# A change to a kernel

A Trainium2 kernel in raw Bass. Each change is traced through the code before it is run; then its result is given, and at the end why.

## The inputs

From the reference program:

~~~python
D_MODEL = 1024
BATCH = 1
SEQ = 1024
DEPTH = 1
DEC_BATCH = 8
DEC_SEQ = 16
PAST_LEN = 256
CHUNK = 64
MIX_WIDTH = D_MODEL
POOL_WIDTH = MIX_WIDTH // 2
POOL_GROUPS = 4
POOL_GROUP_DIM = POOL_WIDTH // POOL_GROUPS
POOL_WINDOWS = (2, 4, 8, 16)
POOL_HIST = max(POOL_WINDOWS) - 1
GMLP_WIDTH = MIX_WIDTH - POOL_WIDTH
GMLP_HEADS = 4
GMLP_HEAD_DIM = GMLP_WIDTH // GMLP_HEADS
GMLP_CHUNK = 128
PEER_HEADS = 8
PEER_NKEYS = 128
PEER_EXPERTS = PEER_NKEYS * PEER_NKEYS
PEER_TOPK = 16
PEER_DKEY = 256
PEER_DHALF = PEER_DKEY // 2
PEER_BLOCK = 256
N_MOD = 6
EPS = 1e-6
kernel_name = "hybrid_pool_gmlp_peer_stream_step"
_drawn_inputs = setup_inputs
def setup_inputs(seed: int = 0) -> dict:
    key = jax.random.key(seed)
    ks = jax.random.split(key, 24)
    f32 = jnp.float32
    nrm = lambda k, shape, s: (jax.random.normal(k, shape, f32) * s).astype(f32)
    D = D_MODEL
    return {
        "x_prompt": nrm(ks[0], (BATCH, SEQ, D), 1.0),
        "x_sample": nrm(ks[1], (DEC_BATCH, DEC_SEQ, D), 1.0),
        "cache_pool": nrm(ks[2], (DEPTH, DEC_BATCH, POOL_HIST, POOL_WIDTH), 1.0),
        "c_prompt": nrm(ks[3], (BATCH, D), 1.0),
        "c_sample": nrm(ks[4], (DEC_BATCH, D), 1.0),
        "w_ada": nrm(ks[5], (DEPTH, D, N_MOD * D), 0.5 * D ** -0.5),
        "b_ada": nrm(ks[6], (DEPTH, N_MOD * D), 0.01),
        "g_norm1": 1.0 + nrm(ks[7], (DEPTH, D), 0.02),
        "w_in": nrm(ks[8], (DEPTH, D, POOL_WIDTH + 2 * GMLP_WIDTH), D ** -0.5),
        "pool_w": nrm(ks[9], (DEPTH, POOL_GROUPS, POOL_GROUP_DIM, POOL_GROUP_DIM), POOL_GROUP_DIM ** -0.5),
        "pool_scale": 1.0 + nrm(ks[10], (DEPTH, POOL_WIDTH), 0.02),
        "gmlp_norm_g": 1.0 + nrm(ks[11], (DEPTH, GMLP_WIDTH), 0.02),
        "gmlp_ws": nrm(ks[12], (DEPTH, GMLP_HEADS, GMLP_CHUNK, GMLP_CHUNK), GMLP_CHUNK ** -0.5),
        "gmlp_bs": nrm(ks[13], (DEPTH, GMLP_HEADS, GMLP_CHUNK), 0.02),
        "w_out": nrm(ks[14], (DEPTH, MIX_WIDTH, D), MIX_WIDTH ** -0.5),
        "g_norm2": 1.0 + nrm(ks[15], (DEPTH, D), 0.02),
        "peer_wq": nrm(ks[16], (DEPTH, D, PEER_HEADS * PEER_DKEY), D ** -0.5),
        "peer_keys": nrm(ks[17], (DEPTH, PEER_HEADS, 2, PEER_NKEYS, PEER_DHALF), PEER_DHALF ** -0.5),
        "peer_u": nrm(ks[18], (DEPTH, PEER_EXPERTS, D), D ** -0.5),
        "peer_v": nrm(ks[19], (DEPTH, PEER_EXPERTS, D), PEER_HEADS ** -0.5),
        "g_final": 1.0 + nrm(ks[20], (D,), 0.02),
    }
def setup_inputs(seed=0):
    import zlib
    import numpy as np
    out = dict(_drawn_inputs(seed))
    spreads = {}
    factors = {'b_ada': 4.083,
     'g_norm1': 2.884,
     'pool_scale': 8.0,
     'gmlp_norm_g': 7.663,
     'gmlp_bs': 22.408,
     'g_norm2': 24.644,
     'g_final': 8.916}
    for name, (base, spread) in spreads.items():
        noise = np.random.default_rng([zlib.crc32(name.encode()), seed]).standard_normal(out[name].shape)
        drawn = base * np.exp(spread * noise) if base else spread * noise
        out[name] = __import__('jax').numpy.asarray(drawn.astype(out[name].dtype))
    for name, factor in factors.items():
        out[name] = (out[name] * factor).astype(out[name].dtype)
    return out
~~~

## The kernel

This version passes the check below. Parts that the changes do not touch are left out, as marked.

~~~python
import concourse.bass as bass
from concourse import mybir
from contextlib import ExitStack
F32 = mybir.dt.float32
F32R = mybir.dt.float32r
BF16 = mybir.dt.bfloat16
U32 = mybir.dt.uint32
ALU = mybir.AluOpType
ACT = mybir.ActivationFunctionType
AX = mybir.AxisListType
P = 128
D = 1024
# ... lines 13 to 15 left out
TILES = 9
PICKED = 4
MIXED = PICKED - 1
DENSE = TILES - PICKED
# ... lines 20 to 23 left out
HEADS = 8
TOPK = 16
NKEYS = 128
BLOCK = 64
BLOCKS = DENSE * P // BLOCK
BATCH = 8
# ... lines 30 to 35 left out
class Order:
    def __init__(self, eng, sem):
        self.eng, self.sem, self.base, self.n = eng, sem, 0, 0
# ... lines 39 to 43 left out
    def settle(self):
        self.eng.wait_ge(self.sem, self.base + self.n)
# ... lines 46 to 55 left out
def expert_memory(shared):
    ff = shared[:, 0:DENSE * D].rearrange("p (t d) -> p t d", t=DENSE)
    u0, u1, row = (shared[:, (DENSE + n) * D:(DENSE + n + 1) * D] for n in range(3))
    rows = [shared[:, (DENSE + 3 + n) * D:(DENSE + 4 + n) * D] for n in range(4)]
    return ff, [u0, u1], row, rows
def wait(eng, sem, value):
    if not isinstance(value, int) or value > 0:
        eng.wait_ge(sem, value)
# ... lines 64 to 68 left out
    S = sems(nc, "mod", "c_in ident bias norm_g silu cT_ps cT w0 w1 w2 rows_ps rows scaled stored w_in")
# ... lines 70 to 146 left out
class Tile:
    def __init__(self, j, offset=0):
        self.j, self.offset = j, offset
        self.n = j * 2 + offset
        self.half = j + offset // 2
        self.s = offset % 2
        known = isinstance(j, int)
# ... lines 154 to 157 left out
def mixing(nc, ctx, x_prompt, x_sample, cache_pool, pool_w, pool_scale, gmlp_g, gmlp_ws, gmlp_bs, w_out, wq,
           ident_in, bands_in, shared, mod_rows, x1_rows, h2_rows, h2T_tiles, pool_prompt_out, pool_sample_out,
           v_sample_out):
    S = sems(nc, "mix", "passed consts early mods_in mods_sample w_out_in x0 x1 r0 r1 ws_ps ws_sb wm bs_rep zero "
                             "sumsq mean rstd h_scaled h hT_ps hT z_ps zp zu zv v_squared v_summed vmean vrstd "
                             "v_scaled vn diff diffT pool pool_mixed gmlp_ps s_biased gmlp_mixed mix mix_read "
                             "x1_ready sumsq2 mean2 rstd2 h2_scaled h2 h2T_ps h2T x1_out0 x1_out1 h2_out h2T_out outs wq")
# ... lines 165 to 167 left out
    with ExitStack() as mem:
# ... lines 169 to 203 left out
        h2 = sbuf(nc, mem, "h2", [P, D])
# ... lines 205 to 214 left out
        def periods(eng, period):
            period(Tile(0, 0))
            period(Tile(0, 1))
            with eng.Fori(1, 3) as j:
                period(Tile(j, 0))
                period(Tile(j, 1))
            for t in range(6, TILES):
                period(Tile(3, t - 6))
        @block.sync
        def _(sp):
            def src(t):
                if t.sample:
                    return x_sample.rearrange("b t d -> (b t) d")
                return x_prompt[0, bass.ds(t.n * P, P), :]
# ... lines 229 to 263 left out
            def period(t):
                if not (t.last or t.after(1).last):
                    load_x(t.after(2))
                if not (t.first or t.last):
                    load_residual(t.after(1))
            periods(sp, period)
# ... lines 270 to 283 left out
        def _(pool):
# ... lines 285 to 293 left out
            def store_x1(t):
                pool.wait_ge(S.h2, t.n + 1)
                pool.sem_inc(S.passed, 1)
                pool.dma_start(x1_rows[bass.ds(t.n, 1), :, :].rearrange("a p d -> p (a d)"), x1[t.s][:, :])\
                    .then_inc(x1_stored[t.s], 16)
            def store_h2(t):
                pool.sem_inc(S.passed, 1)
                pool.dma_start(h2_rows[bass.ds(t.n, 1), :, :].rearrange("a p d -> p (a d)"), h2[:, :])\
# ... lines 302 to 305 left out
            def store_h2T(t):
                pool.wait_ge(S.h2T, t.n * 2 + 2)
                pool.sem_inc(S.passed, 1)
                pool.dma_start(h2T_tiles[bass.ds(t.n, 1), :, :].rearrange("a p d -> p (a d)"),
                               h2T[:, :, :].rearrange("p k t -> p (k t)")).then_inc(S.h2T_out, 16)
            def period(t):
                if not t.first:
                    root_x1(t.after(-1))
                if not (t.last or t.after(1).last):
                    root(t.after(2))
                if not t.first:
                    store_x1(t.after(-1))
                    store_h2(t.after(-1))
                    store_h2T(t.after(-1))
                if not t.last:
                    head_roots(t.after(1))
# ... lines 322 to 327 left out
            periods(pool, period)
# ... lines 329 to 337 left out
        def _(act):
# ... lines 339 to 348 left out
            def copy_hT(t):
                act.wait_ge(S.hT_ps, t.n + 1)
                wait(act, S.z_ps, t.n * 3)
                for half in (slice(0, 4), slice(4, 8)):
                    nc.scalar.activation(hT[:, half, :], t_ps[:, half, :], ACT.Copy).then_inc(S.hT, 1)
            def copy_h2T(t):
                act.wait_ge(S.h2T_ps, t.n + 1)
                wait(act, S.h2T_out, t.n * 16)
                for half in (slice(0, 4), slice(4, 8)):
                    nc.scalar.activation(h2T[:, half, :], t_ps[:, half, :], ACT.Copy).then_inc(S.h2T, 1)
            def take_p(t):
                act.wait_ge(S.z_ps, t.n * 3 + 1)
                nc.scalar.activation(p[t.s][:, :], z_ps[:, 0, :], ACT.Copy).then_inc(S.zp, 1)
# ... lines 362 to 370 left out
            def period(t):
                if not t.last:
                    copy_hT(t.after(1))
                if not t.first:
                    square_x1(t.after(-1))
                act.wait_ge(S.diff, t.n + 1)
                nc.scalar.activation(diffT[:, :, :], diff_ps[:, :, :], ACT.Copy).then_inc(S.diffT, 1)
                if not (t.last or t.after(1).last):
                    square_x(t.after(2))
                if not t.last:
                    take_p(t.after(1))
                    take_u(t.after(1))
                if not t.first:
                    copy_h2T(t.after(-1))
                if not t.last:
                    take_v(t.after(1))
# ... lines 387 to 392 left out
            periods(act, period)
# ... lines 394 to 396 left out
        def _(dve):
# ... lines 398 to 412 left out
            def norm_x1(t):
# ... lines 414 to 417 left out
                nc.vector.scalar_tensor_tensor(out=h2[:, :], in0=x1[t.s][:, :], scalar=rstd2[:, :],
# ... lines 419 to 421 left out
                nc.vector.tensor_tensor(h2[:, :], h2[:, :], mods[:, kind, SHIFT2, :], ALU.add).then_inc(S.h2, 1)
# ... lines 423 to 455 left out
            def period(t):
                if not t.first:
                    add_mix(t.after(-1))
                mix_gmlp(t)
                if not t.first:
                    mean_x1(t.after(-1))
                mix_pool(t)
                if not t.first:
                    norm_x1(t.after(-1))
                if not (t.last or t.after(1).last):
                    norm_x(t.after(2))
                if not t.last:
                    norm_v(t.after(1))
# ... lines 469 to 484 left out
            periods(dve, period)
# ... lines 486 to 489 left out
        def _(pe):
            def transpose_h(t):
                pe.wait_ge(S.h, t.n + 1)
                if not (isinstance(t.n, int) and t.n < 3):
# ... lines 494 to 541 left out
            def transpose_h2(t):
                pe.wait_ge(S.h2, t.n + 1)
# ... lines 544 to 549 left out
                for k in range(KD):
                    last = nc.tensor.transpose(t_ps[:, k, :], h2[:, k * P:(k + 1) * P], ident[:, :])
# ... lines 552 to 560 left out
            def period(t):
                if not t.last:
                    transpose_h(t.after(1))
                difference(t)
                mix_tokens(t)
                if not t.last:
                    project(t.after(1), 0)
                mix_channels(t)
                if not t.last:
                    project(t.after(1), 1)
                if not t.first:
                    transpose_h2(t.after(-1))
                if not t.last:
                    project(t.after(1), 2)
                project_out(t)
# ... lines 576 to 587 left out
            periods(pe, period)
            transpose_h2(Tile(0, TILES - 1))
def routing(nc, ctx, wq, keys, u_table, v_table, ident_in, shared, h2_rows, h2T_tiles, gate_blocks, picks):
    S = sems(nc, "route", "passed consts wq experts_in iota h2 keys_ps keysT q_ps q qT_ps qT scores "
                               "scores_used shifted exp gate_ready keyed slotsT_ps slotsT left_hot left "
                               "right_hot right place_ps placed out0 out1 best_key key_wide first_keyed dve expert picked row_in used "
# ... lines 594 to 598 left out
    with ExitStack() as mem:
# ... lines 600 to 621 left out
        slots = sbuf(nc, mem, "slots", [P, 3, HEADS, TOPK])
# ... lines 623 to 633 left out
        x_ps = psum(nc, mem, "x_ps", [P, 4, P])
        place_ps = psum(nc, mem, "place_ps", [P, 2, 4, NKEYS])
        stored = [S.out0, S.out1]
        ids, idsT, gatesT, acts = picks
        fetched = dense[0][:, :, :].rearrange("p (n i) j -> p n (i j)", n=8)
        token_row = dense[1][:, 0:D // BLOCK, :].rearrange("p i j -> p (i j)")
        row_loaded = [S.u0, S.u1, S.u2, S.u3, S.u4, S.u5, S.u6, S.u7]
        SLOTS = HEADS * TOPK
        BATCHES = P // BATCH
        key4 = best_key[:, :, :].rearrange("p (h s) k -> p h s k", s=2)
# ... lines 644 to 663 stand in the diff
                .then_inc(S.consts, 16)
            sp.dma_start(ident[:, :], ident_in).then_inc(S.consts, 16)
            sp.dma_start(h2T[:, :, :].rearrange("p k t -> p (k t)"), h2T_tiles[0, :, :]).then_inc(S.h2, 16)
            sp.dma_start(token_row, h2_rows[0, :, :]).then_inc(S.row_in, 16)
            sp.dma_start(wq_sb[3], wq[:, 3 * HALF:4 * HALF].rearrange("(k p) n -> p k n", p=P)).then_inc(S.wq, 16)
# ... lines 669 to 693 stand in the diff
        @block.gpsimd
        def _(pool):
            pool.iota(iota_rank[:, :, :], pattern=[[1, TOPK], [0, TOPK]], base=0, channel_multiplier=0,
                      allow_small_or_imprecise_dtypes=True).then_inc(S.iota, 1)
            pool.iota(iota_keys[:, :, :], pattern=[[1, NKEYS], [0, BATCH]], base=0, channel_multiplier=0,
                      allow_small_or_imprecise_dtypes=True).then_inc(S.iota, 1)
            def fetch(slot):
                if slot >= 8:
                    pool.wait_ge(S.used, slot - 7)
                pool.indirect_dma_start(
                    out=fetched[:, slot % 8, :], out_offset=None, in_=u_table,
# ... lines 705 to 711 stand in the diff
                    pool.wait_ge(S.right_hot, d * BATCHES + b + 1)
                    nc.gpsimd.tensor_tensor(
                        right[b % 2][:, :, :], right_hot[b % 2][:, :, :].rearrange("p i t -> p t i"),
                        gateT[:, b * BATCH:(b + 1) * BATCH].rearrange("p (t o) -> p t o", o=1)
                        .to_broadcast([P, BATCH, NKEYS]), ALU.mult).then_inc(S.right, 1)
            def period(choose, done, prepare):
                indexed, placed = split(done)
                if placed is not None:
                    place(placed)
# ... lines 721 to 727 stand in the diff
            act.wait_ge(S.keys_ps, 1)
            nc.scalar.activation(keysT[:, :, :], s_ps[:, :, :], ACT.Copy).then_inc(S.keysT, 1)
            def take_q(t, b):
                n = t * 4 + b
                act.wait_ge(S.q_ps, n + 1)
                wait(act, S.qT_ps, n)
                nc.scalar.activation(q[:, :, :].rearrange("p a c -> p (a c)"), q_ps[:, :], ACT.Copy).then_inc(S.q, 1)
            def take_qT(t, b):
                act.wait_ge(S.qT_ps, t * 4 + b + 1)
                wait(act, S.scores, t * 4)
                nc.scalar.activation(qT[:, b * 4:b * 4 + 4, :], x_ps[:, :, :], ACT.Copy).then_inc(S.qT, 1)
            def take_slots(t):
                act.wait_ge(S.slotsT_ps, t + 1)
                nc.scalar.activation(keyT[:, :, :], x_ps[:, 0:2, :], ACT.Copy).then_inc(S.slotsT, 1)
# ... lines 742 to 752 stand in the diff
                if s:
                    act.wait_ge(S.first_keyed, t + 1)
                else:
                    wait(act, S.keyed, t)
                nc.scalar.activation(key_wide[:, :, :, :],
                                     key4[:, :, s, :].rearrange("p h (a o) -> p h a o", o=1)
                                     .to_broadcast([P, HEADS, TOPK, TOPK]), ACT.Copy).then_inc(S.key_wide, 1)
            def left_rows(d, b):
                act.wait_ge(S.left_hot, d * BATCHES + b + 1)
                wait_for_placed(act, d, b)
                nc.scalar.activation(left[b % 2][:, :, :], left_hot[b % 2][:, :, :].rearrange("p i t -> p t i"),
                                     ACT.Copy).then_inc(S.left, 1)
            def take_gates(d, b):
                half = b * 2 // BATCHES
                if b * 2 % BATCHES == 0:
                    wait(act, stored[half], d * 16)
                for g in range(2):
                    act.wait_ge(S.place_ps, (d * BATCHES + b) * 2 + g + 1)
                    at = b * BATCH % BLOCK + g * 4
                    nc.scalar.activation(dense[half][:, :, at:at + 4].rearrange("p i t -> p t i"),
                                         place_ps[:, g, :, :], ACT.Copy).then_inc(S.placed, 1)
            def period(choose, done, prepare):
                indexed, placed = split(done)
                if prepare is not None:
                    take_q(prepare, 0)
                if indexed is not None:
                    take_index(indexed)
                if placed is not None:
                    take_slots(placed)
                if prepare is not None:
                    take_qT(prepare, 0)
# ... lines 784 to 792 stand in the diff
                        take_qT(prepare, b // 4 + 1)
                    if choose is not None and b == 6:
                        widen_keys(choose, 0)
                    if choose is not None and b == 12:
                        act.wait_ge(S.shifted, choose + 1)
                        nc.scalar.activation(soft[:, :, :], soft[:, :, :], ACT.Exp).then_inc(S.exp, 1)
# ... lines 799 to 809 stand in the diff
            PER_TILE = 139
            dve.wait_ge(S.iota, 2)
            dve.wait_ge(S.keysT, 1)
            best4 = best[:, :, :].rearrange("p (h s) k -> p h s k", s=2)
            sums = work[:, 0:HEADS * SUMS].rearrange("p (h n) -> p h n", h=HEADS)
# ... lines 815 to 842 left out
            def best_pairs(t, rows):
# ... lines 844 to 854 left out
                for n, part in enumerate((low, high)):
# ... lines 856 to 865 left out
                    if part is low:
# ... lines 867 to 871 left out
            def chosen_ranks(t, rows):
# ... lines 873 to 913 left out
                    own.then(nc.vector.tensor_tensor(hit[:, :, 0:n, :], hit[:, :, 0:n, :], hit[:, :, n:2 * n, :],
                                                     ALU.add))
                nc.vector.tensor_tensor(slots[:, 0:2, :, :].rearrange("p s h k -> p (s h) k"), hit[:, :, 0, :],
                                        hit[:, :, 1, :], ALU.add).then_inc(S.keyed, 1)
            def expert_ids(t):
# ... lines 919 to 926 stand in the diff
                nc.vector.tensor_tensor_reduce(out=fetched[:, slot % 8, :], in0=fetched[:, slot % 8, :], in1=token_row,
                                               scale=1.0, scalar=0.0, op0=ALU.mult, op1=ALU.add,
                                               accum_out=acts[:, slot:slot + 1]).then_inc(S.used, 1)
            def softmax(t):
                dve.wait_ge(S.exp, t + 1)
                own.then(nc.vector.tensor_reduce(total[:, :], soft[:, :, :], AX.X, ALU.add))
                own.then(nc.vector.reciprocal(total[:, :], total[:, :]))
                nc.vector.tensor_tensor(slots[:, 2, :, :], soft[:, :, :],
# ... lines 935 to 937 left out
            def hot_rows(d, b):
                keys_iota = iota_keys[:, :, :]
                def key(n):
                    return keyT[:, n, b * BATCH:(b + 1) * BATCH].rearrange("p (o t) -> p o t", o=1)\
                        .to_broadcast([P, NKEYS, BATCH])
                wait(dve, S.right, d * BATCHES + max(b - 1, 0))
                nc.vector.tensor_tensor(right_hot[b % 2][:, :, :], key(1), keys_iota, ALU.is_equal)\
                    .then_inc(S.right_hot, 1)
                wait(dve, S.left, d * BATCHES + max(b - 1, 0))
                nc.vector.tensor_tensor(left_hot[b % 2][:, :, :], key(0), keys_iota, ALU.is_equal)\
                    .then_inc(S.left_hot, 1)
            def period(choose, done, prepare):
                indexed, placed = split(done)
                def rows(b):
# ... lines 952 to 963 stand in the diff
                    best_pairs(choose, rows)
                    chosen_ranks(choose, rows)
                    if picks_rows(choose):
                        expert_ids(choose)
                    softmax(choose)
# ... lines 969 to 975 stand in the diff
            for n in range(HP):
                last = nc.tensor.transpose(s_ps[:, n, :], work[:, n * P:(n + 1) * P], ident[:, :])
            last.then_inc(S.keys_ps, 1)
            def product(t, b, steps=range(KD)):
# ... lines 980 to 986 stand in the diff
                    last = nc.tensor.matmul(q_ps[:, :], h2T[:, k, :], wq_sb[b][:, k, :],
                                            start=k == 0, stop=k == KD - 1)
                if KD - 1 in steps:
                    last.then_inc(S.q_ps, 1)
            def turn(t, b):
                pe.wait_ge(S.q, t * 4 + b + 1)
                wait(pe, S.qT, t * 4 + b)
                for n in range(4):
                    last = nc.tensor.transpose(x_ps[:, n, :], q[:, n, :], ident[:, :])
                last.then_inc(S.qT_ps, 1)
            def scores(t, b):
                pe.wait_ge(S.qT, t * 4 + b + 1)
                if b == 0:
                    wait(pe, S.scores_used, t)
                for n in range(b * 4, b * 4 + 4):
                    last = nc.tensor.matmul(s_ps[:, n, :], qT[:, n, :], keysT[:, n, :], start=True, stop=True)
# ... lines 1003 to 1009 stand in the diff
                    last = nc.tensor.transpose(x_ps[:, n, :], slots[:, n, :, :].rearrange("p h k -> p (h k)"),
                                               ident[:, :])
                last.then_inc(S.slotsT_ps, 1)
            def place(d, b):
                n = d * BATCHES + b
                pe.wait_ge(S.left, n + 1)
                pe.wait_ge(S.right, n + 1)
                for g in range(2):
                    pe.wait_ge(S.placed, n * 2 + g + 1)
                    for j in range(4):
                        last = nc.tensor.matmul(place_ps[:, g, j, :], right[b % 2][:, g * 4 + j, :],
                                                left[b % 2][:, g * 4 + j, :], start=True, stop=True)
                    last.then_inc(S.place_ps, 1)
            def period(choose, done, prepare):
                indexed, placed = split(done)
                if prepare is not None:
                    product(prepare, 0)
                if done is not None:
                    turn_slots(done)
                if prepare is not None:
                    product(prepare, 1, range(0, 5))
                    if done is not None:
                        pe.wait_ge(S.slotsT, done * 2 + 2)
                    turn(prepare, 0)
# ... lines 1034 to 1040 stand in the diff
                        if b in (0, 4, 8):
                            turn(prepare, b // 4 + 1)
                        if b in range(9, 13):
                            scores(prepare, b - 9)
            pe.wait_ge(S.keysT, 1)
            for b in range(4):
                product(0, b, range(0, 2))
                if b:
                    turn(0, b - 1)
                product(0, b, range(2, KD))
                if b:
# ... lines 1052 to 1058 stand in the diff
        whole = [[sbuf(nc, again, n.format("all"), [P, width])[:, :] for n in row] for row in names]
    rest = [[sbuf(nc, mem, n.format("lo"), [P, width], F32R)[:, :] for n in row] for row in names]
    return whole, rest
def experts(nc, ctx, u_table, v_table, g_final, ident_in, shared, mod_rows, x1_rows, h2_rows, sums_rows, gate_blocks,
            picks, y_prompt, y_sample):
    S = sems(nc, "exp", "passed consts zero h_hi h_lo u0 u1 gates0 gates1 v00 v01 v10 v11 uT_ps uT_hi uT_lo act_ps gelu "
                             "m m_hi m_lo v_hi0 v_hi1 v_lo0 v_lo1 y_ps y_free g_last gate2_0 gate2_1 "
                             "x1_0 x1_1 x1_2 x1_3 weighted summed "
                             "sumsq mean rstd final stored column row_in row0 row1 row2 row3 used quad0 quad1 "
# ... lines 1068 to 1071 left out
    TOKENS = DENSE * P
    GROUPS_A = 2
    GROUP = TOKENS // GROUPS_A
    OUTPUTS = 2 * DENSE
    RING = 2
    SEGMENT = PAIRS // PICKED
    PER_PAIR = P // SEGMENT
    DOTS = (PICKED - 1) * P
    ROWS = DOTS + P
    MIXED_PAIRS = MIXED * SEGMENT
    with ExitStack() as mem:
        ff, u, token_row, rows = expert_memory(shared)
        ids, idsT, gatesT, acts = picks
# ... lines 1085 to 1102 left out
        h_raw = [ff[:, t, :] for t in range(DENSE)]
# ... lines 1104 to 1109 left out
        def total(t):
            if t >= PICKED:
                return ff[:, t - PICKED, :]
# ... lines 1113 to 1127 left out
        def pairs(eng, pair):
            for s in range(PICKED):
                pair(s * SEGMENT, 0, s * SEGMENT // 2, s, opens=s)
                looped = SEGMENT // 2 - 1 - int(s == PICKED - 1)
                with eng.Fori(0, looped) as i:
# ... lines 1133 to 1137 left out
        def _(sp):
            for loaded in (S.u0, S.u1, S.row_in):
                sp.sem_inc(loaded, 16)
            sp.dma_start(ident[:, :], ident_in).then_inc(S.consts, 16)
            def load_u(e, s):
                wait(sp, S.uT_ps, e)
                sp.dma_start(u[s], u_table[bass.ds(e * P, P), :]).then_inc(u_loaded[s], 16)
            def load_v(c, parity, j):
                sp.dma_start(v_all[j][parity], v_table[bass.ds((c * 2 + j) * P, P), :])\
                    .then_inc(v_loaded[j][parity], 16)
            def load_gates(c, parity):
                sp.dma_start(gates[parity][:, :, :, :],
                             gate_blocks[:, :, bass.ds(c * 2, 2), :].rearrange("n p i j -> p n (i j)"))\
                    .then_inc(gates_loaded[parity], 16)
            def store(t):
                if t < PROMPT_TILES:
                    dst = y_prompt[0, t * P:(t + 1) * P, :]
                else:
                    dst = y_sample.rearrange("b t d -> (b t) d")
                sp.dma_start(dst, total(t)).then_inc(S.stored, 16)
            def pair(c, parity, half, s, opens=None):
                last = isinstance(c, int) and c == PAIRS - 1
                if opens is not None and 1 <= opens < PICKED - 1:
                    sp.wait_ge(S.used, opens * P)
                    sp.dma_start(token_row, h2_rows[opens + 1, :, :]).then_inc(S.row_in, 16)
                if not last:
                    load_u(c * 2 + 3, 1)
# ... lines 1165 to 1167 left out
                if not last:
                    wait(sp, S.m, c * 2 * GROUPS_A)
                    load_gates(c + 1, 1 - parity)
                if not (isinstance(c, int) and c >= PAIRS - 2):
                    load_u(c * 2 + 4, 0)
                if not last:
# ... lines 1174 to 1183 stand in the diff
            x1_loaded = [S.x1_0, S.x1_1, S.x1_2, S.x1_3]
            sp.wait_ge(S.mixed1, MIXED_PAIRS)
            sp.dma_start(g_last, g_final.partition_broadcast(P)).then_inc(S.g_last, 16)
            sp.dma_start(gate2[0], mod_rows[0, GATE2, :].partition_broadcast(P)).then_inc(S.gate2_0, 16)
            for b in range(STREAMS):
                sp.dma_start(gate2[1][b * STEP:(b + 1) * STEP, :], mod_rows[1 + b, GATE2, :].partition_broadcast(STEP))\
                    .then_inc(S.gate2_1, 16)
            sp.wait_ge(S.sums_out, 16 * MIXED)
            for t in range(MIXED):
# ... lines 1193 to 1199 left out
            for n in range(TILES):
# ... lines 1201 to 1203 left out
                if n >= 2:
                    sp.wait_ge(S.final, n - 1)
                    store(FINAL[n - 2])
            for n in (TILES - 2, TILES - 1):
                sp.wait_ge(S.final, n + 1)
                store(FINAL[n])
            sp.wait_ge(S.stored, TILES * 16)
        @block.gpsimd
        def _(pool):
# ... lines 1213 to 1215 left out
            def fetch_row(n):
# ... lines 1217 to 1220 left out
                t, slot = min(n // P + 1, PICKED - 1), n % P
                pool.indirect_dma_start(
                    out=rows[n % 4], out_offset=None, in_=u_table if n < DOTS else v_table,
                    in_offset=bass.IndirectOffsetOnAxis(ap=ids[:, t, slot:slot + 1], axis=0))\
                    .then_inc(row_loaded[n % 4], 16)
            def fetch_v(c, half, q):
                t, token = c // SEGMENT, q * 32 + c % SEGMENT * 2 + half
                if c and half == 1 and q == 0:
                    pool.wait_ge(S.sums_out, t * 16) if t else None
                pool.indirect_dma_start(
                    out=quads[half][q], out_offset=None, in_=v_table,
                    in_offset=bass.IndirectOffsetOnAxis(ap=idsT[:, t, token:token + 1], axis=0))\
                    .then_inc(quad_loaded[half], 16)
            def fetch_half(c, half, n):
                if c and c < MIXED_PAIRS:
                    pool.wait_ge(mixed[half], c)
                for step, q in enumerate((1, 2, None, 3, None, None, 0, None)):
                    if q is None:
                        fetch_row(n)
# ... lines 1240 to 1249 stand in the diff
                fetch_half(c, 1, c * PER_PAIR + 4)
                fetch_half(c + 1, 0, c * PER_PAIR + 8)
            pool.wait_ge(S.gate2_0, 16)
            pool.wait_ge(S.gate2_1, 16 * STREAMS)
            pool.wait_ge(S.zero, 2)
            for n in range(TILES + 2):
                if n < TILES:
                    t = FINAL[n]
                    if t >= PICKED:
                        pool.wait_ge(S.y_free, RING + (PAIRS - 1) * OUTPUTS + (t - PICKED) * 2 + 2)
                    elif t >= MIXED:
# ... lines 1261 to 1270 left out
        def _(act):
            def split_h(t):
                nc.scalar.activation(h_hi[:, :, t * P:(t + 1) * P], h_raw[t].rearrange("p (k t) -> p k t", k=KD),
                                     ACT.Copy).then_inc(S.h_hi, 1)
            def uT(e, s):
                act.wait_ge(S.uT_ps, e + 2)
                wait(act, S.act_ps, e * GROUPS_A - GROUPS_A)
                for n in range(2):
                    nc.scalar.activation(uT_hi[s][:, n * 4:n * 4 + 4, :], uT_ps[:, n * 4:n * 4 + 4, :], ACT.Copy)\
                        .then_inc(S.uT_hi, 1)
            def split_v(parity, half, j):
                act.wait_ge(v_loaded[j][parity], half * 16 + 16)
                nc.scalar.activation(v_hi[j][parity], v_all[j][parity], ACT.Copy).then_inc(v_hi_done[j], 1)
# ... lines 1284 to 1287 left out
            def round_m(c, parity, j):
                act.wait_ge(S.m, (c * 2 + j) * GROUPS_A + GROUPS_A)
                nc.scalar.activation(m_hi[j][parity], m_all[j][parity], ACT.Copy).then_inc(S.m_hi, 1)
            def take_sums(t):
                act.wait_ge(S.mixed1, (t + 1) * SEGMENT)
                for n in range(2):
                    nc.scalar.activation(sums[:, n * HALF:(n + 1) * HALF], picked_ps[n][:, :], ACT.Copy)\
                        .then_inc(S.sums, 1)
            def pair(c, parity, half, s, opens=None):
# ... lines 1297 to 1299 left out
                if not (isinstance(c, int) and c <= 1):
                    act.wait_ge(S.y_ps, (c - 1) * OUTPUTS)
                gelu(c, parity, 0, 0)
                if opens is not None and opens < MIXED:
                    act.wait_ge(S.turned, opens + 1)
                    nc.scalar.activation(mT[:, :], picked_ps[0][:, 0:P], ACT.Gelu).then_inc(S.slot_act, 1)
                if opens == MIXED:
# ... lines 1307 to 1311 left out
                if not (isinstance(c, int) and c == PAIRS - 1):
# ... lines 1313 to 1319 left out
            for n in range(2):
                nc.scalar.activation(uT_hi[0][:, n * 4:n * 4 + 4, :], uT_ps[:, n * 4:n * 4 + 4, :], ACT.Copy)\
                    .then_inc(S.uT_hi, 1)
            for t in range(DENSE):
# ... lines 1324 to 1332 left out
        def _(dve):
# ... lines 1334 to 1362 left out
            def use(c, k):
                n = c * PER_PAIR + k
                t, slot = n // P + 1, n % P
                if n >= DOTS:
                    add_row(n, slot)
                    return
                if slot == 0:
                    dve.wait_ge(S.row_in, t * 16)
                    dve.wait_ge(S.turned, t)
                dve.wait_ge(row_loaded[n % 4], n // 4 * 16 + 16)
                nc.vector.tensor_tensor_reduce(out=rows[n % 4], in0=rows[n % 4], in1=token_row,
                                               scale=1.0, scalar=0.0, op0=ALU.mult, op1=ALU.add,
                                               accum_out=acts[:, slot:slot + 1]).then_inc(S.used, 1)
            def add_row(n, slot):
                if slot == 0:
                    dve.wait_ge(S.mixed0, MIXED_PAIRS)
                dve.wait_ge(row_loaded[n % 4], n // 4 * 16 + 16)
                if slot == 0:
                    nc.vector.tensor_scalar(added, rows[n % 4], mT[:, 0:1], None, ALU.mult).then_inc(S.used, 1)
                else:
                    dve.wait_ge(S.used, n)
                    nc.vector.scalar_tensor_tensor(out=added, in0=rows[n % 4], scalar=mT[:, slot:slot + 1], in1=added,
                                                   op0=ALU.mult, op1=ALU.add).then_inc(S.used, 1)
            def weigh_slots(t):
                dve.wait_ge(S.slot_act, t + 1)
                nc.vector.tensor_tensor(mT[:, :], mT[:, :], gatesT[:, t, :], ALU.mult).then_inc(S.mT, 1)
# ... lines 1389 to 1400 left out
            def pair(c):
                opens, closes = c % SEGMENT == 0, (c + 1) % SEGMENT == 0
                uT(c * 2 + 1, 1)
                if not opens:
                    use(c, 0)
                    use(c, 1)
# ... lines 1407 to 1412 left out
                else:
                    use(c, 2)
# ... lines 1415 to 1419 left out
                use(c, 0 if opens else 3)
                collect(c - 1, 4)
                if opens:
                    use(c, 1)
# ... lines 1424 to 1426 left out
                if opens:
                    use(c, 2)
                    use(c, 3)
                use(c, 4)
                weigh(c, 1, 0)
                collect(c - 1, 6)
                use(c, 5)
                collect(c - 1, 7)
                split_v(c, 0)
                use(c, 6)
# ... lines 1437 to 1439 left out
                use(c, 7)
# ... lines 1441 to 1445 left out
            for t in range(DENSE):
# ... lines 1447 to 1486 left out
        def _(pe):
# ... lines 1488 to 1495 left out
            def first_product(e, s, n):
                if n == 0:
                    pe.wait_ge(S.uT_lo, e * 2 + 2)
                if isinstance(e, int) and e == 0:
                    pe.wait_ge(S.h_lo, (3, DENSE)[n])
# ... lines 1501 to 1507 left out
            def second_product(c, parity, outputs):
                if isinstance(c, int) and c < 0:
# ... lines 1510 to 1538 left out
            def pair(c, parity, half, s, opens=None):
                final = isinstance(c, int) and c == PAIRS - 1
                flags = (opens is not None, isinstance(c, int) and c % SEGMENT == SEGMENT - 1)
                mixes = s < MIXED
# ... lines 1543 to 1545 left out
                if opens is not None and mixes:
# ... lines 1547 to 1563 left out
def program(nc, a, outs):
    y_prompt, y_sample, pool_prompt_out, pool_sample_out, v_sample_out = outs
    with ExitStack() as ctx:
        mod_rows = nc.dram_tensor("mod_rows", (1 + STREAMS, MODS, D), F32, kind="Internal").ap()
        x1_rows = nc.dram_tensor("x1_rows", (TILES, P, D), F32, kind="Internal").ap()
        h2T_tiles = nc.dram_tensor("h2T_tiles", (TILES, P, D), F32, kind="Internal").ap()
        h2_rows = nc.dram_tensor("h2_rows", (TILES, P, D), F32, kind="Internal").ap()
        sums_rows = nc.dram_tensor("sums_rows", (PICKED, P, D), F32, kind="Internal").ap()
        gate_blocks = nc.dram_tensor("gate_blocks", (BLOCKS, P, NKEYS, BLOCK), F32, kind="Internal").ap()
        shared = ctx.enter_context(nc.sbuf_tensor("shared", [P, SHARED], F32))
        with nc.cleanup_on_exit():
            modulation(nc, ctx, a["c_prompt"], a["c_sample"], a["w_ada"][0], a["b_ada"][0], a["g_norm1"][0],
                       a["g_norm2"][0], a["identity"], a["w_in"][0], shared, mod_rows)
            mixing(nc, ctx, a["x_prompt"], a["x_sample"], a["cache_pool"], a["pool_w"][0],
                   a["pool_scale"][0], a["gmlp_norm_g"][0], a["gmlp_ws"][0], a["gmlp_bs"][0], a["w_out"][0],
                   a["peer_wq"][0], a["identity"], a["bands"], shared, mod_rows, x1_rows, h2_rows, h2T_tiles,
                   pool_prompt_out, pool_sample_out, v_sample_out)
        picks = (sbuf(nc, ctx, "ids", [P, PICKED, P], U32), sbuf(nc, ctx, "idsT", [P, PICKED, P], U32),
                 sbuf(nc, ctx, "gatesT", [P, PICKED, P]), sbuf(nc, ctx, "acts", [P, P]))
        routing(nc, ctx, a["peer_wq"][0], a["peer_keys"][0], a["peer_u"][0], a["peer_v"][0], a["identity"], shared,
                h2_rows, h2T_tiles, gate_blocks, picks)
        experts(nc, ctx, a["peer_u"][0], a["peer_v"][0], a["g_final"], a["identity"], shared, mod_rows, x1_rows,
                h2_rows, sums_rows, gate_blocks, picks, y_prompt, y_sample)
# ... lines 1587 to 1624 left out
~~~

## The check

Each version is built for the chip and then run in the instruction-level simulator with its race detector on. The run must end, and the outputs must be finite and agree with the reference within bounds. A version can fail by a data race, a semaphore race, a deadlock, NaN or inf, wrong values, a read of memory that it has not written, or a refusal by the build. The simulator fills memory that was never written with NaN and refuses most reads of bytes that still belong to an earlier tile.

## Change 1, to the kernel above

~~~diff
--- before.py
+++ after.py
@@ -644,20 +644,24 @@
         block = mem.enter_context(nc.Block())
         def wait_for_placed(eng, d, b):
             wait(eng, S.place_ps, d * (BATCHES * 2) + max(b - 1, 0) * 2)
-        def periods(eng, period):
+        ORDER = [0, 1, *range(PICKED, TILES), *range(2, PICKED)]
+        FIRST_DENSE = ORDER.index(PICKED)
+        def periods(period):
             period(0, None, 1)
-            for t in range(1, PICKED + 1):
-                period(t, t - 1, t + 1)
-            with eng.Fori(PICKED + 1, TILES - 1) as t:
-                period(t, t - 1, t + 1)
+            for n in range(1, TILES - 1):
+                period(n, n - 1, n + 1)
             period(TILES - 1, TILES - 2, None)
             period(None, TILES - 1, None)
-        def picks_rows(t):
-            return isinstance(t, int) and t < PICKED
+        def picks_rows(n):
+            return ORDER[n] < PICKED
         def split(done):
             if done is None:
                 return None, None
             return (done, None) if picks_rows(done) else (None, done)
+        def dots(done, b):
+            if done is None or done >= 2:
+                return range(0)
+            return range((done * BATCHES + b) * 4, (done * BATCHES + b) * 4 + 4)
         @block.sync
         def _(sp):
             sp.dma_start(work.rearrange("k (n c) -> k n c", n=HP), keys.rearrange("h s k c -> k (h s) c"))\
@@ -669,25 +673,23 @@
             def load_h2(t):
                 sp.wait_ge(S.q_ps, t * 4)
                 sp.dma_start(h2T[:, :, :].rearrange("p k t -> p (k t)"),
-                             h2T_tiles[bass.ds(t, 1), :, :].rearrange("a p d -> p (a d)")).then_inc(S.h2, 16)
+                             h2T_tiles[ORDER[t], :, :]).then_inc(S.h2, 16)
             def store(d):
                 for half in range(2):
                     sp.wait_ge(S.placed, d * 32 + 2 + 16 * (half + 1))
-                    sp.dma_start(gate_blocks[bass.ds(d * 2 + half, 1), :, :, :].rearrange("a p i j -> p (a i j)"),
+                    sp.dma_start(gate_blocks[d * 2 + half, :, :, :].rearrange("p i j -> p (i j)"),
                                  dense[half][:, :, :].rearrange("p i j -> p (i j)")).then_inc(stored[half], 16)
-            for t in range(1, TILES - 1):
+            for t in range(1, TILES):
                 load_h2(t)
-            store(0)
-            load_h2(TILES - 1)
-            store(1)
+                if t >= FIRST_DENSE + 3:
+                    store(t - FIRST_DENSE - 3)
             sp.wait_ge(S.q_ps, TILES * 4)
             ff, u, row, rows = expert_memory(shared)
             for dst, src in ((u[0], u_table[0:P, :]), (u[1], u_table[P:2 * P, :]), (row, h2_rows[1, :, :])):
                 sp.dma_start(dst, src).then_inc(S.experts_in, 16)
             for d in range(DENSE):
                 sp.dma_start(ff[:, d, :], h2T_tiles[PICKED + d, :, :]).then_inc(S.experts_in, 16)
-            for d in range(2, DENSE):
-                store(d)
+            store(DENSE - 1)
             sp.wait_ge(S.experts_in, (3 + DENSE) * 16)
             for half in range(2):
                 sp.wait_ge(stored[half], DENSE * 16)
@@ -705,7 +707,7 @@
                     in_offset=bass.IndirectOffsetOnAxis(ap=ids[:, 0, slot:slot + 1], axis=0))\
                     .then_inc(row_loaded[slot % 8], 16)
             def place(t):
-                d = t - PICKED
+                d = t - FIRST_DENSE
                 pool.wait_ge(S.slotsT, t * 2 + 2)
                 for b in range(BATCHES):
                     wait_for_placed(pool, d, b)
@@ -721,7 +723,7 @@
             pool.wait_ge(S.picked, 1)
             for slot in range(SLOTS):
                 fetch(slot)
-            periods(pool, period)
+            periods(period)
         @block.scalar
         def _(act):
             act.sem_inc(S.placed, 2)
@@ -742,11 +744,11 @@
                 nc.scalar.activation(gateT[:, :], x_ps[:, 2, :], ACT.Copy).then_inc(S.slotsT, 1)
             def take_index(t):
                 act.wait_ge(S.slotsT_ps, t + 1)
-                nc.scalar.activation(idsT[:, t, :], x_ps[:, 0, :], ACT.Copy).then_inc(S.slotsT, 1)
-                if t < MIXED:
-                    nc.scalar.activation(gatesT[:, t, :], x_ps[:, 2, :], ACT.Copy).then_inc(S.slotsT, 1)
+                nc.scalar.activation(idsT[:, ORDER[t], :], x_ps[:, 0, :], ACT.Copy).then_inc(S.slotsT, 1)
+                if ORDER[t] < MIXED:
+                    nc.scalar.activation(gatesT[:, ORDER[t], :], x_ps[:, 2, :], ACT.Copy).then_inc(S.slotsT, 1)
                 else:
-                    nc.scalar.activation(gatesT[:, t, :], slots[:, 2, :, :].rearrange("p h k -> p (h k)"), ACT.Copy)\
+                    nc.scalar.activation(gatesT[:, ORDER[t], :], slots[:, 2, :, :].rearrange("p h k -> p (h k)"), ACT.Copy)\
                         .then_inc(S.slotsT, 1)
             def widen_keys(t, s):
                 act.wait_ge(S.best_key, t + 1)
@@ -784,9 +786,9 @@
                     take_q(prepare, 1)
                 for b in range(BATCHES):
                     if placed is not None:
-                        left_rows(placed - PICKED, b)
+                        left_rows(placed - FIRST_DENSE, b)
                         if b:
-                            take_gates(placed - PICKED, b - 1)
+                            take_gates(placed - FIRST_DENSE, b - 1)
                     if prepare is not None and b in (4, 8):
                         take_q(prepare, b // 4 + 1)
                     if prepare is not None and b in (1, 5, 9):
@@ -799,11 +801,11 @@
                     if choose is not None and b == 14:
                         widen_keys(choose, 1)
                 if placed is not None:
-                    take_gates(placed - PICKED, BATCHES - 1)
+                    take_gates(placed - FIRST_DENSE, BATCHES - 1)
             for b in range(4):
                 take_q(0, b)
                 take_qT(0, b)
-            periods(act, period)
+            periods(period)
         @block.vector
         def _(dve):
             own = Order(dve, S.dve)
@@ -919,8 +921,8 @@
                 dve.wait_ge(S.keyed, t + 1)
                 nc.vector.scalar_tensor_tensor(out=slots[:, 0, :, :], in0=slots[:, 0, :, :], scalar=float(NKEYS),
                                                in1=slots[:, 1, :, :], op0=ALU.mult, op1=ALU.add).then_inc(S.expert, 1)
-                dve.wait_ge(S.expert, t + 1)
-                nc.vector.tensor_copy(ids[:, t, :], slots[:, 0, :, :].rearrange("p h k -> p (h k)"))\
+                dve.wait_ge(S.expert, ORDER[t] + 1)
+                nc.vector.tensor_copy(ids[:, ORDER[t], :], slots[:, 0, :, :].rearrange("p h k -> p (h k)"))\
                     .then_inc(S.picked, 1)
             def use(slot):
                 dve.wait_ge(row_loaded[slot % 8], slot // 8 * 16 + 16)
@@ -952,12 +954,11 @@
                     if b == 0 and done is not None:
                         dve.wait_ge(S.slotsT, done * 2 + 2)
                     if placed is not None:
-                        hot_rows(placed - PICKED, b)
-                    if indexed is not None:
-                        if indexed == 0 and b == 0:
-                            dve.wait_ge(S.row_in, 16)
-                        for slot in range(2):
-                            use((indexed * BATCHES + b) * 2 + slot)
+                        hot_rows(placed - FIRST_DENSE, b)
+                    if done == 0 and b == 0:
+                        dve.wait_ge(S.row_in, 16)
+                    for slot in dots(done, b):
+                        use(slot)
                 if choose is not None:
                     own.loop(choose * PER_TILE)
                     two_lists(choose, rows)
@@ -969,7 +970,7 @@
                 else:
                     for b in range(BATCHES):
                         rows(b)
-            periods(dve, period)
+            periods(period)
         @block.tensor
         def _(pe):
             pe.wait_ge(S.consts, 32)
@@ -980,7 +981,7 @@
                 if 0 in steps:
                     if b == 0:
                         pe.wait_ge(S.h2, t * 16 + 16)
-                    if isinstance(t, int) and t == 0 and b == 3:
+                    if t == 0 and b == 3:
                         pe.wait_ge(S.wq, 16)
                     wait(pe, S.q, t * 4 + b)
                 for k in steps:
@@ -1003,7 +1004,7 @@
                 last.then_inc(S.scores, 1)
             def turn_slots(t):
                 if picks_rows(t):
-                    pe.wait_ge(S.expert, t + 1)
+                    pe.wait_ge(S.expert, ORDER[t] + 1)
                 pe.wait_ge(S.keyed, t + 1)
                 pe.wait_ge(S.gate_ready, t + 1)
                 for n in (0, 2) if picks_rows(t) else range(3):
@@ -1034,7 +1035,7 @@
                     product(prepare, 1, range(5, KD))
                 for b in range(BATCHES):
                     if placed is not None:
-                        place(placed - PICKED, b)
+                        place(placed - FIRST_DENSE, b)
                     if prepare is not None:
                         if b < 8:
                             product(prepare, 2 + b // 4, range(b % 4 * 2, b % 4 * 2 + 2))
@@ -1052,7 +1053,7 @@
                     scores(0, b - 1)
             turn(0, 3)
             scores(0, 3)
-            periods(pe, period)
+            periods(period)
 def whole_and_rest(nc, mem, name, width):
     names = [[f"{name}_{{}}{j}{s}" for s in range(2)] for j in range(2)]
     with ExitStack() as again:
@@ -1174,10 +1175,10 @@
                     wait(sp, S.y_ps, c * OUTPUTS)
                     for j in range(2):
                         load_v(c + 1, 1 - parity, j)
+            load_gates(0, 0)
+            load_u(2, 0)
             for j in range(2):
                 load_v(0, 0, j)
-            load_gates(0, 0)
-            load_u(2, 0)
             pairs(sp, pair)
             def load_x1(n):
                 sp.dma_start(x1[n % 4], x1_rows[FINAL[n], :, :]).then_inc(x1_loaded[n % 4], 16)
@@ -1240,10 +1241,10 @@
                         n += 1
                     elif c < MIXED_PAIRS:
                         fetch_v(c, half, q)
+            for q in (1, 2, 3, 0):
+                fetch_v(0, 0, q)
             for n in range(4):
                 fetch_row(n)
-            for q in (1, 2, 3, 0):
-                fetch_v(0, 0, q)
             pool.wait_ge(S.h_lo, DENSE)
             pool.memset(ff[:, :, :], 0.0).then_inc(S.zero, 1)
             for c in range(PAIRS):
~~~

### Trace

1. The diff, hunk by hunk.
 - `ORDER`, `FIRST_DENSE`, `periods(period)`, `picks_rows(n)` and `dots`: tiles become positions, and the hardware loop is unrolled.
 - SP: `load_h2` reads `h2T_tiles[ORDER[t]]`; `store` uses plain indices; stores are interleaved with loads.
 - Pool, ACT, DVE, PE: `placed - PICKED` becomes `placed - FIRST_DENSE`; `idsT`, `gatesT`, `ids` and the `S.expert` waits use `ORDER[t]`; the dot products use `dots`.
 - Experts SP: gates and `u` tile 2 load before `v`. Experts Pool: `fetch_v(0,0,q)` comes before the first `fetch_row`.

2. Order by hand. `ORDER = [0, 1, 4, 5, 6, 7, 8, 2, 3]`, so `FIRST_DENSE = 2`. The calls are (0,None,1), then (n,n-1,n+1) for n = 1..7, then (8,7,None), then (None,8,None). Positions 0, 1, 7, 8 are picked tiles 0, 1, 2, 3; positions 2..6 are dense tiles 4..8, giving d = 0..4. `gate_blocks[d * 2 + half]` therefore still holds dense tile d at block 2d+half. Every `placed` is in 2..6.

3. Which counters go by position and which by picked tile? `S.keyed`, `S.gate_ready`, `S.slotsT_ps`, `S.q_ps` and `S.scores` rise per position and are waited with `t`. `S.expert` rises only in `expert_ids`, so it reads 1, 2, 3, 4 at positions 0, 1, 7, 8. The waits are `ORDER[t] + 1` = 1, 2, 3, 4. A wait of `t + 1` would have asked for 8 at position 7, but both waits were changed. They match.

4. `S.slotsT`: `take_index` adds 2 in either branch (tile 3 through `slots`), and `take_slots` adds one in the printed key copy and one in the gate copy. It reaches 2·(t+1) after position t, as `done * 2 + 2` requires, 18 after position 8.

5. Row dots. At done = 0, b = 0 gives slots 0..3 and b = 15 gives 60..63; at done = 1, b = 0 gives 64..67 and b = 15 gives 124..127. All 128 are used once and in order. Pool fetches slot 8 after `S.used` 1 and slot 127 after 120, and does so before its first `place`. Its start needs only `S.picked` 1, met by DVE at the end of period 0, so DVE's first `use` in period 1 has a supplier. `done == 0 and b == 0` keeps the `S.row_in` wait before the first read of `token_row`.

6. Does ACT overwrite `fetched` or `token_row` (both inside `dense`) before the dots finish? The first `take_gates(0, 0)` is in period 3 and waits `S.place_ps` 1. That needs `S.left` and `S.right`, which need `hot_rows(0, 0)` on DVE, issued after slot 127 in period 2. VectorE's queue is strict FIFO, and each `use` waited for its row's DMA. The chain is the old one with done = 1 in place of done = 3, so this closes.

7. SP against the others, a possible cycle. `store(t - 5)` follows `load_h2(t)` for t = 5..8.
 - t = 5: `load_h2(5)` waits `S.q_ps` 20 (products of position 4, period 3); `store(0)` waits `S.placed` 18 and 34, from done = 2, also period 3. `load_h2(6)` is needed only in period 5.
 - t = 6: `S.q_ps` 24 in period 4, `store(1)` from period 4; `take_gates(1, ·)` needs `stored` 16, issued already.
 - t = 8: `S.q_ps` 32 in period 6, `store(3)` also period 6; `take_gates(4, ·)` in period 7 needs `stored` 64, supplied by `store(3)`.
 - Afterwards `S.q_ps` 36 comes from period 7 and `store(4)` from done = 6, period 7.
 No wait points forward, and the final `stored` value is 5·16 = `DENSE * 16`.

8. `h2T` reuse: `load_h2(t)` waits for all four products of position t-1 before overwriting, and PE waits `S.h2` at 16(t+1). One load is in flight at a time. `[P, D]` slices match on both sides.

9. The expert loads into `shared` still follow `S.q_ps` 36. Work now running later than that on picked tiles touches `slots`, `ids`, `idsT` and `gatesT`; the last three are created outside `routing`, `slots` by its own `sbuf` call. Whether other routing buffers sit in `shared` is in lines left out, but the release condition is no earlier than before.

10. Picked tiles at the end: does `turn_slots(8)` overwrite `x_ps` while ACT still reads position 7's transposes? It waits `S.keyed` 9, and DVE reaches that only after `slotsT` 16, waited in `rows(0)` of period 8. `slots` overwriting has the same guard. ACT's tile 3 gate copy reads `slots[:, 2]` after `slotsT_ps` 9, itself after `gate_ready` 9.

11. Do the last `idsT[:, 3]` and `gatesT[:, 3]` writes finish before the experts start? DVE's last period waits `S.slotsT` 18, which both complete. `ids[:, 3]` is written on DVE ahead of the softmax whose `gate_ready` feeds that 18. The block-end code is not printed, but these chains precede DVE's arrival there.

12. Pool reads of `gateT` by the previous dense tile: PE's `place(d, 15)` waits `S.right`, and PE's next `turn_slots` comes later in its program, so `take_slots` cannot overwrite early. Between dense and picked tiles `take_index` leaves `keyT` and `gateT` alone.

13. DVE's `own.loop(choose * PER_TILE)`: integer positions 0..8 in sequence. `expert_ids` uses `S.expert` and `S.picked`, not `own`, so picked and dense positions can share 139 per tile. `wait` skips zero integers, as at d = 0, b = 0.

14. Experts SP: `load_u(2, 0)` waits `S.uT_ps` 2 before `v` loads are issued. Can that wait depend on `v`? ACT's `uT(e)` waits `e + 2` for its tile, so 2 means tile 0 is transposed, which needs `u0` (raised by SP first) and `ident` (issued before). PE's preamble is left out; nothing printed ties it to `v`. `load_gates(0, 0)` has no wait.

15. Experts Pool: `fetch_v(0, 0, q)` skips its `if c` wait and writes `quads[0]`; `fetch_row(0..3)` writes `rows[0..3]`. The semaphores are separate, so exchanging them alters only issue order.

16. Forecast: no step leads to a failure. The riskiest new access is the `take_gates` write into `dense` five tiles earlier in relation to the row dots; it is closed by `act.wait_ge(S.place_ps, ...)` through `hot_rows`, behind the last `use` on DVE. Remaining doubt is in the unprinted PE preamble of the experts and in the omitted buffer layout. The change is expected to pass.

Verdict before the run: it passes the check (chance of passing: 87 in 100).

### Result

The version passed the check. It also gave the right result on a Trainium2 chip.

## Why change 1 passed

A near version deadlocked:

~~~text
DeadlockException: Deadlock detected!
simulate(): machine quiescent with 11 timeline(s) still parked — deadlock:
  Core 0: DVE waits for an instruction of its own.
  The program has branches, so an instruction said to be still to come may never run.
  Core 0: DVE is stuck at I-5661 (TensorCopy, kernel.py:925): route_expert (Sem132) is 3 and must be >= 8. DVE I-5852 (TensorScalarPtr, kernel.py:922) would add 1, but comes 162 instructions after this wait, on the same engine.
[cut]
~~~

From that version to this one:

~~~diff
--- before.py
+++ after.py
@@ -922,5 +922,5 @@
                 nc.vector.scalar_tensor_tensor(out=slots[:, 0, :, :], in0=slots[:, 0, :, :], scalar=float(NKEYS),
                                                in1=slots[:, 1, :, :], op0=ALU.mult, op1=ALU.add).then_inc(S.expert, 1)
-                dve.wait_ge(S.expert, t + 1)
+                dve.wait_ge(S.expert, ORDER[t] + 1)
                 nc.vector.tensor_copy(ids[:, ORDER[t], :], slots[:, 0, :, :].rearrange("p h k -> p (h k)"))\
                     .then_inc(S.picked, 1)
@@ -1005,5 +1005,5 @@
             def turn_slots(t):
                 if picks_rows(t):
-                    pe.wait_ge(S.expert, t + 1)
+                    pe.wait_ge(S.expert, ORDER[t] + 1)
                 pe.wait_ge(S.keyed, t + 1)
                 pe.wait_ge(S.gate_ready, t + 1)
~~~

The fragile place is the mix of two counters. After the reorder, `t` in `expert_ids` and `turn_slots` is a position, and `ORDER` puts picked tiles 0, 1, 2, 3 at positions 0, 1, 7, 8. `S.expert` rises only when `picks_rows` holds, so it reads 1, 2, 3, 4 there. `dve.wait_ge(S.expert, ORDER[t] + 1)` and the same wait on `pe` ask for exactly those values. `S.keyed` and `S.gate_ready` rise at every position and rightly keep `t + 1`.

The near version waited for `t + 1`. Positions 0 and 1 gave 1 and 2, which fit. At position 7 it asked for 8 after three increments: "route_expert (Sem132) is 3 and must be >= 8", at the `tensor_copy` into `ids`. The next increment, I-5852, lies 162 instructions behind the wait on the same engine, and even the full count is 4. PE's wait with `t + 1` would also have been unreachable; alone it was not run. In the kernel before the change the picked tiles were positions 0 to 3, so `t + 1` was the count itself.

The rule comes from the code, confirmed by the message: a wait must use the index that its increments count.

The trace in hindsight. The forecast was right. Step 3 decided it: it counted 1, 2, 3, 4 against `ORDER[t] + 1` and named the 8 that `t + 1` would demand, which the near run shows. One phrase of step 16 is false: "five tiles earlier in relation to the row dots". The last dot moved from done = 3 to done = 1 and the first `take_gates` from position 4 to position 2, so in relation to the dots it did not move, as step 6 said. Step 16 also called that access the riskiest new one and did not mention the `S.expert` waits. Steps 9 and 14 left the buffer layout and the experts' PE preamble open; the pass shows no failure from either.

To carry over. When a loop is reordered so that its index becomes a position, check each wait against what its semaphore counts: one raised in only some passes needs the count of those passes, not the position.
